# A change to a kernel

A Trainium2 kernel in Tile. Each change is traced through the code before it is run; then its result is given, and at the end why.

## The inputs

From the reference program:

~~~python
D_MODEL = 1024
BATCH = 1
SEQ = 256
DEPTH = 2
REL_BUCKETS = 32
REL_MAX_EXACT = 16
REL_MAX_DIST = 128
ATTN_HEADS = 8
GLA_HEADS = 4
GLA_DK = 64
GLA_DV = 128
GLA_RANK = 16
GLA_TAU = 16.0
GLA_CHUNK = 64
SWA_HEADS = ATTN_HEADS
SWA_KV_HEADS = 2
SWA_DH = 64
SWA_WINDOW = 128
MOBA_HEADS = ATTN_HEADS
MOBA_KV_HEADS = 2
MOBA_DH = 128
MOBA_BLOCK = 256
MOBA_TOPK = 3
MOBA_Q_CHUNK = 32
EPS = 1e-6
A_WIDTH = GLA_HEADS * GLA_DV
B_WIDTH = SWA_HEADS * SWA_DH
C_WIDTH = MOBA_HEADS * MOBA_DH
EVEN_WIDTH = A_WIDTH + B_WIDTH
EVEN_SPLITS = (GLA_HEADS * GLA_DK, GLA_HEADS * GLA_DK, A_WIDTH, GLA_RANK, A_WIDTH,
               B_WIDTH, SWA_KV_HEADS * SWA_DH, SWA_KV_HEADS * SWA_DH, B_WIDTH)
EVEN_COLS = 2832
ODD_SPLITS = (C_WIDTH, MOBA_KV_HEADS * MOBA_DH, MOBA_KV_HEADS * MOBA_DH, C_WIDTH)
ODD_COLS = 2560
N_EVEN = (DEPTH + 1) // 2
N_ODD = DEPTH // 2
PLE_DIM = 256
N_EVEN_2 = (DEPTH + 1) // 2
N_ODD_2 = DEPTH // 2
DA_HEADS = 4
DA_HEAD_DIM = 64
ROPE_THETA = 500000.0
def setup_inputs(seed=0):
    out = dict(first_inputs(seed))
    for name, value in second_inputs(seed + 1).items():
        if name != "x":
            out[name + "_2"] = value
    for name, value in third_inputs(seed + 2).items():
        if name != "x":
            out[name + "_3"] = value
    return out
def setup_inputs(seed=0):
    import zlib
    import numpy as np
    out = dict(_drawn_inputs(seed))
    spreads = {}
    factors = {'c_ln_b_2': 2.748,
     'attn_norm_g_3': 2.7,
     'mla_q_norm_g_3': 8.0,
     'mla_kv_norm_g_3': 8.0,
     'ffn_norm_g_3': 4.087,
     'final_norm_g_3': 2.979}
    for name, (base, spread) in spreads.items():
        noise = np.random.default_rng([zlib.crc32(name.encode()), seed]).standard_normal(out[name].shape)
        drawn = base * np.exp(spread * noise) if base else spread * noise
        out[name] = jnp.asarray(drawn.astype(out[name].dtype))
    for name, factor in factors.items():
        out[name] = (out[name] * factor).astype(out[name].dtype)
    return out
~~~

## The kernel

This version passes the check below. Parts that the changes do not touch are left out, as marked.

~~~python
import math
from contextlib import ExitStack, contextmanager
import numpy as np
import concourse.bass as bass
import concourse.tile as tile
from concourse import mybir
F32 = mybir.dt.float32
F32R = mybir.dt.float32r
I32 = mybir.dt.int32
U32 = mybir.dt.uint32
AF = mybir.ActivationFunctionType
ALU = mybir.AluOpType
AX = mybir.AxisListType
PSUM = bass.MemoryType.PSUM
DRAM = bass.MemoryType.DRAM
P = 128
D = 1024
NEG = -1.0e30
FF = 2816
NE = 8
EPS = 1e-6
PK_SPEC = [
    ("norm_gain0", 8), ("norm_gain1", 8), ("ln_mix0", 8), ("ln_mix1", 8), ("ln_ffn0", 8),
    ("ln_ffn1", 8), ("ln_ple0", 8), ("ln_ple1", 8), ("final_gain", 8), ("final_norm_2", 8), ("attn_norm", 8), ("ffn_norm", 8),
    ("gla_gain", 1), ("subln", 1), ("mla_q_norm", 2), ("mla_kv_norm", 1), ("gla_b_up", 2),
    ("conv_w", 12), ("b_s", 8), ("sinks", 8), ("lam", 256), ("rel_bias", 8), ("w_up", 256),
    ("router", 64),
]
PK_OFF = {}
_o = 0
for _n, _w in PK_SPEC:
    PK_OFF[_n] = (_o, _w)
    _o += _w
PK_W = _o
def pack_params(I):
    pk = np.zeros((P, PK_W), np.float32)
    def put(name, a):
        o, w = PK_OFF[name]
        assert a.shape[1] == w, name
        pk[:a.shape[0], o:o + w] = a
    def cols(v):
        return np.asarray(v, np.float32).reshape(-1, P).T
    for i in range(2):
        put(f"norm_gain{i}", cols(I["norm_gain"][i]))
        put(f"ln_mix{i}", cols(I["ln_mix_2"][i]))
        put(f"ln_ple{i}", cols(I["ln_ple_2"][i]))
        put(f"ln_ffn{i}", cols(I["ln_ffn_2"][i]))
    put("final_gain", cols(I["final_gain"]))
    put("final_norm_2", cols(I["final_norm_2"]))
    put("attn_norm", cols(I["attn_norm_g_3"][0]))
    put("ffn_norm", cols(I["ffn_norm_g_3"][0]))
    put("gla_gain", cols(I["gla_norm_gain"][0]))
    put("subln", cols(I["a_subln_2"][0]))
    put("mla_q_norm", cols(I["mla_q_norm_g_3"][0]))
    put("mla_kv_norm", cols(I["mla_kv_norm_g_3"][0]))
    put("gla_b_up", cols(I["gla_b_up"][0]))
    put("conv_w", I["a_conv_w_2"][0].reshape(4, P, 3).transpose(1, 0, 2).reshape(P, 12))
    put("b_s", I["c_b_s_2"][0].T)
    put("sinks", np.broadcast_to(I["swa_sinks"][0][None], (P, 8)))
    put("lam", np.broadcast_to(I["a_lambda_2"][0].reshape(1, 256), (P, 256)))
    put("rel_bias", I["rel_bias"])
    put("w_up", I["gla_w_up"][0])
    put("router", I["router_w_2"][0].reshape(8, P, 8).transpose(1, 0, 2).reshape(P, 64))
    return pk
def host_layout(I):
    return {
        "final_gain": I["final_gain"].reshape(1, D),
        "final_norm_2": I["final_norm_2"].reshape(1, D),
        "final_norm_g_3": I["final_norm_g_3"].reshape(1, D),
        "ln_ffn1": I["ln_ffn_2"][1:2],
        "c_ln_g_2": I["c_ln_g_2"].reshape(1, D),
        "c_ln_b_2": I["c_ln_b_2"].reshape(1, D),
        "c_w_sT": np.ascontiguousarray(I["c_w_s_2"][0].transpose(2, 0, 1)),
        "positions_2": np.ascontiguousarray(I["positions_2"].reshape(2, P).T),
    }
def t5_bucket(n):
    n = np.maximum(n, 0)
    nf = np.maximum(n, 1).astype(np.float32)
    large = 16 + (np.log(nf / np.float32(16)) / np.float32(math.log(8.0)) * np.float32(16)).astype(np.int32)
    large = np.minimum(large, 31)
    return np.where(n < 16, n, large)
CONSTS = {
    "ck": [("ident", 128), ("caus", 256), ("ones", 128), ("invf", 8)],
    "ce": [("gmask", 512), ("bd", 128), ("swap64", 128)],
    "cr": [("bk_onehot", 384), ("bk_mask", 384), ("wmask", 256)],
# ... lines 86 to 89 left out
C_OFF, C_W = {}, {}
# ... lines 91 to 96 left out
def constants():
    f = np.float32
    p = np.arange(P)
    C = {g: np.zeros((P, w), f) for g, w in C_W.items()}
    def put(name, a):
        g, o, w = C_OFF[name]
        C[g][:a.shape[0], o:o + w] = a
# ... lines 104 to 143 left out
    return C
class NextX:
    def __init__(s, k, g, row, tag, width, off):
        s.k, s.row, s.off = k, row, off
        s.pair = k.x_pair(tag, [P, 8, width])
        s.ssq = k.ts(8)
        if row is None:
            s.g = g
        else:
            s.grow = k.bcast(row)
            s.g = k.ts(8)
            k.nc.vector.tensor_tensor(out=s.g, in0=k.p(row), in1=g, op=ALU.mult)
    def half(s, i):
        k, nc, h = s.k, s.k.nc, s.k.h
        for cp in (2 * i, 2 * i + 1):
            ps = k.mm([P, 2, 256])
            for c in range(2):
                for t in range(2):
                    nc.tensor.transpose(ps[:, c, t * P:(t + 1) * P], h[:, t, (2 * cp + c) * P:(2 * cp + c + 1) * P], k.ident)
            for c in range(2):
                j = 2 * cp + c
                k.split_ps(s.pair[0][:, j, s.off:s.off + 256], s.pair[1][:, j, s.off:s.off + 256], ps[:, c], s.g[:, j:j + 1])
        cs = slice(512 * i, 512 * i + 512)
        for t in range(2):
            junk = k.t2([P, 512])
            nc.scalar.activation(junk, h[:, t, cs], AF.Square, accum_out=s.ssq[:, 2 * i + t:2 * i + t + 1])
            if s.row is not None:
                junk = k.t2([P, 512])
                nc.vector.tensor_tensor(out=junk, in0=h[:, t, cs], in1=s.grow[:, cs], op=ALU.mult)
                nc.scalar.activation(junk, junk, AF.Square, accum_out=s.ssq[:, 4 + 2 * i + t:5 + 2 * i + t])
    def end(s):
        k, nc = s.k, s.k.nc
        n = 2 if s.row is None else 4
        sq = s.ssq[:, :2 * n].rearrange("p (a b c) -> p a b c", b=2, c=2)
        m = k.ts(n)
        ms = k.ts(2) if s.row is None else k.cp.tile([P, 2], F32, name=k.nm("cp_"))
        mv = m.rearrange("p (a c) -> p a c", c=2)
        nc.vector.tensor_tensor(out=mv, in0=sq[:, :, 0], in1=sq[:, :, 1], op=ALU.add)
        nc.vector.tensor_scalar(ms, m[:, 0:2], 1.0 / D, EPS, op0=ALU.mult, op1=ALU.add)
        if s.row is None:
            s.r = k.rsqrt(ms, 2)
            return
        m2 = k.ts(2)
        nc.vector.tensor_scalar(m2, ms, EPS, None, op0=ALU.mult)
        for t in range(2):
            nc.vector.scalar_tensor_tensor(m2[:, t:t + 1], m[:, 2 + t:3 + t], 1.0 / D, m2[:, t:t + 1], op0=ALU.mult, op1=ALU.add)
        s.r = k.rsqrt(m2, 2)
        s.ms = ms
    def settle(s):
        k, nc, h = s.k, s.k.nc, s.k.h
        r1, grow = k.rsqrt(s.ms, 2), k.bcast(s.row)
        for t in range(2):
            nc.vector.scalar_tensor_tensor(h[:, t], h[:, t], r1[:, t:t + 1], grow, op0=ALU.mult, op1=ALU.mult)
class Last:
    def __init__(s, k):
        s.k = k
        s.ssq = k.ts(4)
        s.grow = k.bcast("final_norm_g_3")
    def half(s, i):
        k, nc, h = s.k, s.k.nc, s.k.h
        cs = slice(512 * i, 512 * i + 512)
        for t in range(2):
            junk = k.t2([P, 512])
            nc.scalar.activation(junk, h[:, t, cs], AF.Square, accum_out=s.ssq[:, 2 * i + t:2 * i + t + 1])
            nc.gpsimd.tensor_tensor(out=h[:, t, cs], in0=h[:, t, cs], in1=s.grow[:, cs], op=ALU.mult)
    def end(s):
        k, nc, h = s.k, s.k.nc, s.k.h
        ms = k.ts(2)
        nc.vector.tensor_tensor(out=ms, in0=s.ssq[:, 0:2], in1=s.ssq[:, 2:4], op=ALU.add)
        nc.vector.tensor_scalar(ms, ms, 1.0 / D, EPS, op0=ALU.mult, op1=ALU.add)
        r = k.rsqrt(ms, 2)
        out = k.A["out"].rearrange("(t p) d -> p t d", p=P)
        for i in range(2):
            cs = slice(512 * i, 512 * i + 512)
            for t in range(2):
                if t == 0:
                    nc.scalar.activation(h[:, t, cs], h[:, t, cs], AF.Copy, scale=r[:, t:t + 1])
                else:
                    nc.vector.tensor_scalar(h[:, t, cs], h[:, t, cs], r[:, t:t + 1], None, op0=ALU.mult)
                nc.sync.dma_start(out[:, t, cs], h[:, t, cs])
class RouterX:
    def __init__(s, k):
        s.k = k
        s.xT, s.hg = k.t8([P, 8, 256]), k.t8([P, 2, D])
        s.ssq = k.ts(4)
        s.grow = k.bcast("ln_ffn1")
        s.lg = k.mm([P, 2, 8])
        s.N = [a.rearrange("p a b -> p (a b)").rearrange("p (t d) -> p t d", t=2) for a in k.x_pair("X", [P, 8, 256])]
    def half(s, i):
        k, nc, h = s.k, s.k.nc, s.k.h
        g, rw = k.p("ln_ffn1"), k.p("router")
        for cp in (2 * i, 2 * i + 1):
            ps = k.mm([P, 2, 256])
            for c in range(2):
                for t in range(2):
                    nc.tensor.transpose(ps[:, c, t * P:(t + 1) * P], h[:, t, (2 * cp + c) * P:(2 * cp + c + 1) * P], k.ident)
            for c in range(2):
                j = 2 * cp + c
                if c == 0:
                    nc.scalar.activation(s.xT[:, j], ps[:, c], AF.Copy, scale=g[:, j:j + 1])
                else:
                    nc.vector.tensor_scalar(s.xT[:, j], ps[:, c], g[:, j:j + 1], None, op0=ALU.mult)
        for j in range(4 * i, 4 * i + 4):
            for t in range(2):
                nc.tensor.matmul(s.lg[:, t], lhsT=s.xT[:, j, t * P:(t + 1) * P], rhs=rw[:, 8 * j:8 * j + 8],
                                 start=(j == 0 and t == 0), stop=(j == 7), skip_group_check=True)
        cs = slice(512 * i, 512 * i + 512)
        for t in range(2):
            nc.gpsimd.tensor_tensor(out=s.hg[:, t, cs], in0=h[:, t, cs], in1=s.grow[:, cs], op=ALU.mult)
            k.split_sb(s.N[0][:, t, cs], s.N[1][:, t, cs], s.hg[:, t, cs])
            junk = k.t2([P, 512])
            nc.scalar.activation(junk, h[:, t, cs], AF.Square, accum_out=s.ssq[:, 2 * i + t:2 * i + t + 1])
    def end(s):
        k = s.k
        s.L = k.sm16()
        k.nc.vector.tensor_copy(s.L, s.lg)
class Spare:
    def __init__(s, k):
        s.k, s.n = k, 0
    def tile(s, shape, dt, tag, name):
        if s.n % 2 == 0:
            s.t = s.k.xp.tile([P, 2 * D], F32, tag="Y" + "hl"[s.n // 2 % 2], name=name)
        s.n += 1
        return s.t[:, :D] if s.n % 2 else s.t[:, D:]
class K:
    UE = 1056
    def __init__(s, ctx, tc, A):
        s.tc, s.nc, s.A = tc, tc.nc, A
        pool = lambda name, bufs, **kw: ctx.enter_context(tc.tile_pool(name=name, bufs=bufs, **kw))
        nc = s.nc
        s.n = 0
        s.cp = pool("cp", 1)
        s.NR, s.NH = 8, 4
        s.wr, s.wh, s.wl = pool("wr", s.NR), pool("wh", s.NH), pool("wl", s.NH)
        s.xp = pool("xp", 1)
        s.sm = pool("sm", 48)
        s.dp = pool("dp", 1, space=DRAM)
        s.ct = {}
        s.h = s.cp.tile([P, 2, D], F32, name="h")
        x = A["x"].rearrange("(t p) d -> p t d", p=P)
        ck = s.cp.tile([P, C_W["ck"]], F32, name="ck")
        s.ct["ck"] = ck
        nc.sync.dma_start(ck[:, :P], A["ck"][:, :P])
        for t in range(2):
            nc.sync.dma_start(s.h[:, t], x[:, t])
        s.pk = s.cp.tile([P, PK_W], F32, name="pk")
        nc.sync.dma_start(s.pk, A["pk"])
        nc.sync.dma_start(ck[:, P:], A["ck"][:, P:])
        s.ident = s.c("ident")
    @contextmanager
    def phase(s, name, b8=0, b4=0, b2=0, b1=0, raw=0, hl=0, ring=None, ps=(("mm", 4), ("acc", 2), ("fil", 2)), extra=()):
        with ExitStack() as st:
            pool = lambda nm, bufs, **kw: st.enter_context(
                s.tc.tile_pool(name=f"{name}_{nm}", bufs=bufs, reuse_waits="tile", **kw))
            s.b8 = pool("b8", b8) if b8 else None
            s.b4 = pool("b4", b4) if b4 else None
            s.b2 = pool("b2", b2) if b2 else None
            s.b1 = pool("b1", b1) if b1 else None
            s.one = pool("one", 1)
            mk = lambda base, n, nm, m: [base] * n + ([pool(nm, m)] * m if m else [])
            s.raws, s.his, s.los = mk(s.wr, s.NR, "xr", raw), mk(s.wh, s.NH, "xh", hl), mk(s.wl, s.NH, "xl", hl)
            if ring is not None:
                s.raws = s.raws + [ring[0]] * ring[1]
            s.nraw = s.nhl = 0
            s.psp = {t: pool(f"ps_{t}", n, space=PSUM) for t, n in ps}
            yield
    def consts(s, g):
        s.ct[g] = s.one.tile([P, C_W[g]], F32, name=s.nm(g))
        s.nc.sync.dma_start(s.ct[g], s.A[g])
    def c(s, name):
        g, o, w = C_OFF[name]
        return s.ct[g][:, o:o + w]
    def p(s, name):
        o, w = PK_OFF[name]
        return s.pk[:, o:o + w]
    def nm(s, b):
        s.n += 1
        return f"{b}{s.n}"
    def t8(s, shape, dt=F32):
        return s.b8.tile(shape, dt, tag="b8", name=s.nm("b8_"))
    def t4(s, shape, dt=F32):
        return s.b4.tile(shape, dt, tag="b4", name=s.nm("b4_"))
    def t2(s, shape, dt=F32):
        return s.b2.tile(shape, dt, tag="b2", name=s.nm("b2_"))
    def t1(s, shape, dt=F32):
        return s.one.tile(shape, dt, name=s.nm("one_"))
    def t1p(s, shape, dt=F32):
        return s.b1.tile(shape, dt, tag="b1", name=s.nm("b1_"))
    def ts(s, n=8, dt=F32):
        return s.sm.tile([P, n], dt, tag="sm", name=s.nm("sm_"))
    def sm16(s):
        return s.cp.tile([P, 2, 8], F32, name=s.nm("cp_"))
    def ps(s, tag, shape=(P, 512)):
        return s.psp[tag].tile(list(shape), F32, tag=tag, name=s.nm(tag))
    def mm(s, shape=(P, 512)):
        return s.ps("mm", shape)
    def acc(s, shape=(P, 512)):
        return s.ps("acc", shape)
    def x_pair(s, tag, shape):
        return tuple(s.xp.tile(shape, F32R, tag=f"{tag}{q}", name=s.nm(f"{tag}{q}_")) for q in "hl")
    def load(s, srcs, kper, n):
        m = kper * n
        raw = s.raws[s.nraw % len(s.raws)].tile([P, s.UE], F32, tag="raw", name=s.nm("raw"))
        s.nraw += 1
        v, o = raw[:, :m].rearrange("p (k n) -> p k n", k=kper), 0
        for src in srcs if isinstance(srcs, tuple) else (srcs,):
            w = src.shape[1]
            s.nc.sync.dma_start(v[:, :, o:o + w], src.rearrange("(k p) n -> p k n", p=P))
            o += w
        return raw, kper, n
    def split(s, raw, kper, n, pad=0):
        nc = s.nc
        m = kper * n
        i = s.nhl % len(s.his)
        s.nhl += 1
        hi = s.his[i].tile([P, s.UE], F32R, tag="hi", name=s.nm("hi"))
        lo = s.los[i].tile([P, s.UE], F32R, tag="lo", name=s.nm("lo"))
        if pad:
            nc.gpsimd.memset(hi[:, m:m + pad].bitcast(F32), 0.0)
            nc.gpsimd.memset(lo[:, m:m + pad].bitcast(F32), 0.0)
        nc.scalar.copy(hi[:, :m], raw[:, :m])
        nc.vector.tensor_tensor(out=lo[:, :m], in0=raw[:, :m], in1=hi[:, :m].bitcast(F32), op=ALU.subtract)
        if pad:
            return hi[:, :m + pad], lo[:, :m + pad]
        v = lambda t: t[:, :m].rearrange("p (k n) -> p k n", k=kper)
        return v(hi), v(lo)
    def pieces(s, W, k0, kc, c0, n):
        kper = max(1, min(kc, s.UE // n))
        return [(k, W[(k0 + k) * P:(k0 + min(k + kper, kc)) * P, c0:c0 + n], min(kper, kc - k)) for k in range(0, kc, kper)]
    def units(s, W, k0, kc, c0, n, pre=()):
        for i, (k, src, kp) in enumerate(s.pieces(W, k0, kc, c0, n)):
            raw = pre[i] if i < len(pre) else s.load(src, kp, n)
            hi, lo = s.split(*raw)
            for j in range(kp):
                yield k + j, hi[:, j], lo[:, j]
    def mm3(s, out, lh, ll, rh, rl, start, stop, skip=False):
        nc = s.nc
        nc.tensor.matmul(out, lhsT=lh, rhs=rh, start=start, stop=False, skip_group_check=skip)
        nc.tensor.matmul(out, lhsT=ll, rhs=rh, start=False, stop=False, skip_group_check=skip)
        nc.tensor.matmul(out, lhsT=lh, rhs=rl, start=False, stop=stop, skip_group_check=skip)
    def TS(s, W, kc, c0, n, xs, toks, outs, pre=()):
        xh, xl = xs
        for k, hi, lo in s.units(W, 0, kc, c0, n, pre):
            for i, o in enumerate(toks):
                s.mm3(outs[i], xh[:, k, o:o + P], xl[:, k, o:o + P], hi, lo, k == 0, k == kc - 1)
    def WS_mm(s, blocks, k, kc, hi, lo, xs, tok0, ntok, started):
        for o, co, bank in blocks:
            st = bank not in started
            started.add(bank)
            s.mm3(o, hi[:, co:co + P], lo[:, co:co + P], xs[0][:, k, tok0:tok0 + ntok], xs[1][:, k, tok0:tok0 + ntok],
                  st, k == kc - 1, True)
    def WS(s, W, kc, c0, n, xs, nblk, tok0=0, ntok=256, tag="fil"):
        per = 2 if ntok <= 256 else 1
        banks = [s.ps(tag, [P, 2, 256] if per == 2 else [P, ntok]) for _ in range(-(-nblk // per))]
        blocks = [(banks[j // per][:, j % per] if per == 2 else banks[j], j * P, j // per) for j in range(nblk)]
        started = set()
        for k, hi, lo in s.units(W, 0, kc, c0, n):
            s.WS_mm(blocks, k, kc, hi, lo, xs, tok0, ntok, started)
        return banks
    def rsqrt(s, ms, n, rows=P):
# ... lines 404 to 418 left out
        return y
    def next_x(s, g, row=None, tag="X", width=256, off=0):
        return NextX(s, g, row, tag, width, off)
    def split_ps(s, hi, lo, ps, scale):
        nc = s.nc
        if scale is None:
            nc.scalar.copy(hi, ps)
            nc.vector.tensor_tensor(out=lo, in0=ps, in1=hi.bitcast(F32), op=ALU.subtract)
        else:
            nc.scalar.activation(hi, ps, AF.Copy, scale=scale)
            nc.vector.scalar_tensor_tensor(lo, ps, scale, hi.bitcast(F32), op0=ALU.mult, op1=ALU.subtract)
    def split_sb(s, hi, lo, x):
        s.nc.scalar.copy(hi, x)
        s.nc.gpsimd.tensor_tensor(out=lo, in0=x, in1=hi.bitcast(F32), op=ALU.subtract)
    def spread(s, r, out=None):
        nc = s.nc
        dg, rb = s.t1([P, 2, P]), s.t1([P, 256]) if out is None else out
        ps = s.mm([P, 2, P])
        for t in range(2):
            nc.vector.tensor_scalar(dg[:, t], s.ident, r[:, t:t + 1], None, op0=ALU.mult)
        for t in range(2):
            nc.tensor.matmul(ps[:, t], lhsT=s.c("ones"), rhs=dg[:, t], start=(t == 0), stop=True, skip_group_check=True)
        nc.scalar.copy(rb, ps.rearrange("p a b -> p (a b)"))
        return rb
    def bc(s, rb, n=2):
        return rb[:, None, :].to_broadcast([P, n, rb.shape[1]])
    def bcast(s, name):
        t = s.t4([P, D])
        s.nc.sync.dma_start(t, s.A[name].to_broadcast([P, D]))
        return t
    def out_proj(s, W, ys, h, nx, tags=("fil", "acc")):
        for nb in range(2):
            o = [s.ps(tags[nb]) for _ in range(2)]
            s.TS(W, 8, nb * 512, 512, ys, [0, P], o)
            cs = slice(nb * 512, (nb + 1) * 512)
            for t in range(2):
                s.nc.vector.tensor_tensor(out=h[:, t, cs], in0=o[t], in1=h[:, t, cs], op=ALU.add)
            nx.half(nb)
        nx.end()
    def evac(s, i, out, ps):
        if i % 2 == 0:
            s.nc.scalar.copy(out, ps)
        else:
            s.nc.vector.tensor_copy(out, ps)
    def probs(s, q, k, add, heads, init, st, ns=(128, 256)):
        nc = s.nc
        mx, neg, sm = st
        E = [s.t2([P, 2, n]) for n in ns]
        c0 = 2 * heads[0]
# ... lines 468 to 483 left out
    def stats(s, nh):
        return [s.t1([P, 2 * nh]) for _ in range(3)]
    def probs_T(s, E0, E1, h):
        pt = s.mm([P, 3, 128])
        s.nc.tensor.transpose(pt[:, 0], E0, s.ident)
        s.nc.tensor.transpose(pt[:, 1], E1[:, :128], s.ident)
        s.nc.tensor.transpose(pt[:, 2], E1[:, 128:], s.ident)
        PT = s.t2([P, 3, 128])
        s.evac(h, PT, pt)
        return PT
    def ahead(s, n, first, second, depth=2):
        got = [first(i) for i in range(min(depth, n))]
        for i in range(n):
            if i + depth < n:
                got.append(first(i + depth))
            second(i, got[i])
    def attend(s, q, k, v, add, init, st, O, meta=None):
        nc = s.nc
        m = 0 if meta is None else 16
        def first(j):
            E = s.probs(q, k, add, (2 * j, 2 * j + 1), init, st, (128 + m, 256 + m))
            if m:
                for t in range(2):
                    nc.gpsimd.tensor_copy(meta[:, t, 2 * j:2 * j + 2], E[t][:, :, :m])
            return E
        def second(j, E):
            PT = [s.probs_T(E[0][:, i, m:], E[1][:, i, m:], i) for i in range(2)]
            for i in range(2):
                h = 2 * j + i
                nc.tensor.matmul(O[0][:, h], lhsT=PT[i][:, 0], rhs=v(h, 0), start=(h == 0), stop=False, skip_group_check=True)
                nc.tensor.matmul(O[1][:, h], lhsT=PT[i][:, 1], rhs=v(h, 0), start=(h == 0), stop=False, skip_group_check=True)
                nc.tensor.matmul(O[1][:, h], lhsT=PT[i][:, 2], rhs=v(h, 1), start=False, stop=False, skip_group_check=True)
        s.ahead(4, first, second)
    def by_head(s, r, t):
        return r.rearrange("p (j t i) -> p j t i", t=2, i=2)[:, :, t][:, :, :, None].to_broadcast([P, 4, 2, 64])
# ... lines 519 to 539 left out
    def tok_to_T(s, x, nblk, gain, Y, y0):
        for j in range(0, nblk, 2):
            ps = s.mm([P, 2, 256])
            for c in range(2):
                for t in range(2):
                    s.nc.tensor.transpose(ps[:, c, t * P:(t + 1) * P], x[:, t, (j + c) * P:(j + c + 1) * P], s.ident)
            s.split_ps(Y[0][:, y0 + j:y0 + j + 2], Y[1][:, y0 + j:y0 + j + 2], ps, gain)
    def rel_tables(s, Bm, Bs):
        nc = s.nc
        cr = s.t4([P, C_W["cr"]])
        s.ct["cr"] = cr
        nc.sync.dma_start(cr, s.A["cr"])
        ps = s.mm()
        nc.tensor.matmul(ps[:8, :384], lhsT=s.p("rel_bias")[:32, :8], rhs=s.c("bk_onehot")[:32], start=True, stop=True)
        rows = s.t2([8, 384])
        nc.vector.tensor_tensor(out=rows, in0=ps[:8, :384], in1=s.c("bk_mask")[:8], op=ALU.add)
        d0, d1 = s.dp.tile([8, 384], F32, name="relrows"), s.dp.tile([P, 8, 384], F32, name="relskew")
        nc.sync.dma_start(d0, rows)
        a = d0[:]
        nc.sync.dma_start(d1, bass.AP(tensor=a.tensor, offset=a.offset, ap=[[0, P], [384, 8], [1, 384]]))
        a = d1[:]
        nc.sync.dma_start(Bm, bass.AP(tensor=a.tensor, offset=a.offset + 127, ap=[[3071, P], [384, 8], [1, 256]]))
        nc.gpsimd.tensor_tensor(out=Bs, in0=Bm, in1=s.c("wmask")[:, None, :].to_broadcast([P, 8, 256]), op=ALU.add)
    def first_x(s, *a, **kw):
        if getattr(s, "x", None) is None:
            s.x = s.next_x(*a, **kw)
            s.x.half(0)
            s.x.half(1)
            s.x.end()
    def block1(s):
        with s.phase("b1", b8=4, b4=7, b2=12):
            s.first_x(s.p("norm_gain0"))
            s.even()
            s.odd()
    def even(s):
        nc, A = s.nc, s.A
        h = s.h
        W = A["w_in_even"][0]
        X = s.x.pair
        ad = s.mm()
        ag = [s.acc(), s.acc()]
        for k, hi, lo in s.units(W, 0, 8, 1024, 528):
            s.mm3(ad[:, :256], hi[:, :P], lo[:, :P], X[0][:, k], X[1][:, k], k == 0, k == 7)
            for t in range(2):
                s.mm3(ag[t], X[0][:, k, t * P:(t + 1) * P], X[1][:, k, t * P:(t + 1) * P], hi[:, 16:], lo[:, 16:], k == 0, k == 7)
        r = s.x.r
        rb = s.spread(r)
        s.consts("ce")
        adT = s.t2([P, 256])
        nc.vector.tensor_tensor(out=adT, in0=ad[:, :256], in1=rb, op=ALU.mult)
        rh = s.t1([P, 2])
        nc.vector.tensor_scalar(rh, r, 0.5, None, op0=ALU.mult)
        def gate(ps):
            g = s.t4([P, 2, 512])
            for t in range(2):
                nc.scalar.activation(g[:, t], ps[t], AF.Tanh, scale=rh[:, t:t + 1])
                nc.vector.scalar_tensor_tensor(g[:, t], g[:, t], 1.0, ps[t], op0=ALU.add, op1=ALU.mult)
            return g
# ... lines 598 to 663 left out
        S = s.t8([P, 2, 4, 256])
# ... lines 665 to 697 left out
        Y = s.x_pair("Y", [P, 8, 256])
        og = s.head_norm(ops, sg, rh)
        st = s.stats(8)
        O = [s.acc([P, 8, 64]) for _ in range(2)]
        half = lambda h_: slice(h_ % 2 * 64, h_ % 2 * 64 + 64)
# ... lines 703 to 728 left out
    def odd(s):
        nc, A = s.nc, s.A
        h = s.h
        W = A["w_in_odd"][0]
        X, r = s.x.pair, s.x.r
        kps, vp = s.mm([P, 2, 256]), s.acc([P, 2, 256])
        for k, hi, lo in s.units(W, 0, 8, 1024, 512):
            s.WS_mm([(kps[:, 0], 0, 0), (kps[:, 1], P, 0)], k, 8, hi, lo, X, 0, 256, set([0]) if k else set())
            for t in range(2):
                s.mm3(vp[:, t], X[0][:, k, t * P:(t + 1) * P], X[1][:, k, t * P:(t + 1) * P], hi[:, 256:], lo[:, 256:], k == 0 and t == 0, k == 7, True)
        rb = s.spread(r)
        kT, cv = s.t2([P, 2, 256]), s.t2([P, 2, 256])
        nc.vector.tensor_tensor(out=kT, in0=kps, in1=s.bc(rb), op=ALU.mult)
        for t in range(2):
            nc.scalar.activation(cv[:, t], vp[:, t], AF.Copy, scale=r[:, t:t + 1])
        qT = s.t8([P, 8, 256])
        for pn in range(2):
            for i, b in enumerate(s.WS(W, 8, pn * 512, 512, X, 4)):
                j = pn * 4 + 2 * i
                nc.vector.scalar_tensor_tensor(qT[:, j:j + 2], b, 128 ** -0.5, s.bc(rb), op0=ALU.mult, op1=ALU.mult)
        oT = s.t8([P, 8, 256])
        st = s.stats(8)
        rs = s.t1([P, 16])
        def first(j):
            return s.probs(lambda h_, t: qT[:, h_, t * P:(t + 1) * P], lambda h_, n: kT[:, h_ // 4, :n],
                           lambda h_, t: s.Bm[:, h_, 128 * (1 - t):], (2 * j, 2 * j + 1), lambda h_, t: -3.0e38, st)
        def second(j, E):
            nc.vector.reciprocal(rs[:, 4 * j:4 * j + 4], st[2][:, 4 * j:4 * j + 4])
            for t in range(2):
                for i in range(2):
                    c = 4 * j + 2 * t + i
                    if t == 0:
                        nc.scalar.activation(E[t][:, i], E[t][:, i], AF.Copy, scale=rs[:, c:c + 1])
                    else:
                        nc.vector.tensor_scalar(E[t][:, i], E[t][:, i], rs[:, c:c + 1], None, op0=ALU.mult)
            PT = [s.probs_T(E[0][:, i], E[1][:, i], i) for i in range(2)]
            o = s.acc([P, 2, 256])
            for i in range(2):
                vv = lambda c: cv[:, c, j // 2 * 128:j // 2 * 128 + 128]
                nc.tensor.matmul(o[:, i], lhsT=vv(0), rhs=PT[i][:, 0:2], start=(i == 0), stop=False, skip_group_check=True)
                nc.tensor.matmul(o[:, i, 128:], lhsT=vv(1), rhs=PT[i][:, 2], start=False, stop=True, skip_group_check=True)
            nc.scalar.activation(oT[:, 2 * j:2 * j + 2], o, AF.Copy, scale=0.5)
        s.ahead(4, first, second)
        gT = s.t8([P, 8, 256])
        for pn in range(2):
            for i, b in enumerate(s.WS(W, 8, 1536 + pn * 512, 512, X, 4)):
                g = gT[:, pn * 4 + 2 * i:pn * 4 + 2 * i + 2]
                nc.vector.tensor_tensor(out=g, in0=b, in1=s.bc(rb), op=ALU.mult)
                th = s.t2([P, 2, 256])
                nc.scalar.activation(th, g, AF.Tanh, scale=0.5)
                nc.vector.scalar_tensor_tensor(g, th, 1.0, g, op0=ALU.add, op1=ALU.mult)
        Y = s.x_pair("Y", [P, 8, 256])
        for i in range(4):
            cs = slice(2 * i, 2 * i + 2)
            nc.vector.tensor_tensor(out=oT[:, cs], in0=oT[:, cs], in1=gT[:, cs], op=ALU.mult)
            s.split_sb(Y[0][:, cs], Y[1][:, cs], oT[:, cs])
        s.x = s.next_x(s.p("ln_mix0"), "final_gain")
        s.out_proj(A["w_out_odd"][0], Y, h, s.x)
    def ffn(s, x, w1, w3, w2, h, nx, filler=None):
        nc = s.nc
        o = [[s.acc(), s.acc()] for _ in range(2)]
        pend = rb = None
        nblocks = FF // P
        groups = [(0, 2)] + [(g, 4) for g in range(2, nblocks, 4)]
        def second(g0, nblk, hp):
            end = g0 + nblk == nblocks
            us = s.units(w2, g0, nblk, 0, D)
            for group in ([list(us)] if end else [[u] for u in us]):
                for nb in range(2):
                    cs = slice(nb * 512, (nb + 1) * 512)
                    for k, hi, lo in group:
                        for t in range(2):
                            s.mm3(o[t][nb], hp[0][:, k, t * P:(t + 1) * P], hp[1][:, k, t * P:(t + 1) * P],
                                  hi[:, cs], lo[:, cs], g0 + k == 0, g0 + k == nblocks - 1)
                    if end:
                        for t in range(2):
                            nc.vector.scalar_tensor_tensor(h[:, t, cs], o[t][nb], x.r[:, t:t + 1], h[:, t, cs], op0=ALU.mult, op1=ALU.add)
                        nx.half(nb)
        for g0, nblk in groups:
            a = s.WS(w1, 8, g0 * P, nblk * P, x.pair, nblk, tag="mm")
            b = s.WS(w3, 8, g0 * P, nblk * P, x.pair, nblk, tag="mm")
            if rb is None:
                rb = s.spread(x.r)
                if filler is not None:
                    filler()
            hp = [s.t4([P, 4, 256], F32R) for _ in range(2)]
            for i in range(nblk // 2):
                sl, hd = s.t2([P, 2, 256]), s.t2([P, 2, 256])
                nc.vector.tensor_tensor(out=sl, in0=a[i], in1=s.bc(rb), op=ALU.mult)
# ... lines 818 to 823 left out
        second(*pend)
        nx.end()
    def ple_in(s, i, pool):
        pin = s.t2([P, 2, 256])
        s.nc.sync.dma_start(pin, s.A["p_2"][i, 0].rearrange("(t p) d -> p t d", p=P))
        pT = [pool([P, 2, 256], F32R) for _ in range(2)]
        s.tok_to_T(pin, 2, None, pT, 0)
        return pT
    def ple_pre(s, i, pT, pp, tag, nbs=(0, 1)):
        for nb in nbs:
            o = [s.ps(tag), s.ps(tag)]
            s.TS(s.A["ple_proj_2"][i], 2, nb * 512, 512, pT, [0, P], o)
            for t in range(2):
                s.evac(t, pp[:, t, nb * 512:(nb + 1) * 512], o[t])
    def ple(s, i, x, pp, nx, pre=((), ()), tags=("acc", "acc")):
        nc, A = s.nc, s.A
        h = s.h
        for nb in range(2):
            o = [s.ps(tags[nb]), s.ps(tags[nb])]
            s.TS(A["ple_gate_2"][i], 8, nb * 512, 512, x.pair, [0, P], o, pre[nb])
            cs = slice(nb * 512, (nb + 1) * 512)
            for t in range(2):
                g = s.t2([P, 512])
                nc.scalar.activation(g, o[t], AF.Sigmoid, scale=x.r[:, t:t + 1])
                nc.vector.tensor_tensor(out=g, in0=g, in1=pp[:, t, cs], op=ALU.mult)
                nc.vector.tensor_tensor(out=h[:, t, cs], in0=h[:, t, cs], in1=g, op=ALU.add)
            nx.half(nb)
        nx.end()
    def trig(s):
        nc = s.nc
        pi_ = s.t1([P, 2], I32)
        nc.sync.dma_start(pi_, s.A["positions_2"])
        pf = s.ts(2)
        nc.vector.tensor_copy(pf, pi_)
        ang, k, t, sn, cs = (s.t1([P, 16]) for _ in range(5))
# ... lines 859 to 863 left out
        for bits in (5, 13, 21, None):
            part = rest if bits is None else math.floor(rest * 2 ** bits) / 2 ** bits
            rest -= part
            nc.vector.scalar_tensor_tensor(ang, k, -part, ang, op0=ALU.mult, op1=ALU.add)
        nc.vector.tensor_scalar(ang, ang, 3.1415925, -3.1415925, op0=ALU.min, op1=ALU.max)
        nc.scalar.activation(sn, ang, AF.Sin)
# ... lines 870 to 873 left out
    def c0(s):
        nc, A = s.nc, s.A
        h = s.h
        W = A["a_w_in_2"][0]
        s.first_x(s.p("ln_mix0"), "final_gain")
        X, r = s.x.pair, s.x.r
        sn, cs = s.trig()
        lam, la, sub8 = s.ts(2), s.t1([P, 1]), s.t1([P, 1])
# ... lines 882 to 926 left out
        half = lambda m: slice(m % 2 * 64, m % 2 * 64 + 64)
        def first(hh):
            return s.probs(lambda m, t: qT[half(m), m // 2, t * P:(t + 1) * P], lambda m, n: kT[half(m), m // 2, :n],
                           lambda m, t: s.c("caus")[:, 128 * (1 - t):], (2 * hh, 2 * hh + 1), lambda m, t: -3.0e38, st)
        def second(hh, E):
# ... lines 932 to 938 left out
            PT = s.probs_T(E[0][:, 0], E[1][:, 0], hh)
# ... lines 940 to 945 left out
        Y = s.x_pair("Y", [P, 8, 256])
# ... lines 947 to 969 left out
    def block2a(s):
        with s.tc.tile_pool(name="b2a_pp", bufs=1) as ppp:
            pp = ppp.tile([P, 2, D], F32, name="pp")
            with s.phase("c0", b8=1, b4=9, b2=12):
                pT = s.ple_in(0, lambda shape, dt: ppp.tile(shape, dt, name=s.nm("pT")))
                s.c0()
                s.ple_pre(0, pT, pp, "acc", (0,))
            with s.phase("ffn0", b4=6, b2=8, raw=4, hl=2, ps=(("mm", 4), ("acc", 4))):
                nx = s.next_x(s.p("ln_ple0"), tag="Y")
                s.ffn(s.x, s.A["ffn_w1_2"][0], s.A["ffn_w3_2"][0], s.A["ffn_w2_2"][0], s.h, nx, lambda: s.ple_pre(0, pT, pp, "mm", (1,)))
                s.x = s.next_x(s.p("ln_mix1"))
                s.ple(0, nx, pp, s.x)
    def block2b(s):
        with s.tc.tile_pool(name="b2b_xr", bufs=9) as ring, s.tc.tile_pool(name="b2b_pp", bufs=1) as ppp:
            pp = ppp.tile([P, 2, D], F32, name="pp")
            with s.phase("gm", b8=2, b4=4, b2=4, ring=(ring, 9)):
                pT = s.ple_in(1, lambda shape, dt: ppp.tile(shape, dt, name=s.nm("pT")))
# ... lines 987 to 994 left out
    def gm(s, pT, pp):
        nc, A = s.nc, s.A
# ... lines 997 to 1000 left out
        W = A["c_w_in_2"][0]
# ... lines 1002 to 1029 left out
        Y = s.x_pair("Y", [P, 8, 256])
# ... lines 1031 to 1046 left out
        nc, A, tc = s.nc, s.A, s.tc
# ... lines 1048 to 1098 left out
        pre = [[s.load(src, kp, 512) for _, src, kp in s.pieces(w, 0, 8, nb * 512, 512)] for nb in range(2)]
# ... lines 1100 to 1110 left out
    def experts(s, N, rR, pos, Am, gt, rest=None):
        X, slots = s.gather(N, pos, Am, 0)
        if rest is not None:
            rest()
        pend = None
        for e in range(NE):
            nxt = []
            r, GT = slots(rR)
            pend = s.expert(e, X, r, GT, gt, pend, (lambda e=e: nxt.append(s.gather(N, pos, Am, e + 1))) if e + 1 < NE else None)
            if nxt:
                X, slots = nxt[0]
        pend[1](pend[0]())
    def gather(s, N, pos, Am, e):
        nc = s.nc
        G = s.t1p([P, 256], F32R)
# ... lines 1126 to 1128 left out
        X = [s.t4([P, 8, 128], F32R) for _ in range(2)]
# ... lines 1130 to 1136 left out
        def slots(rR):
            ps, r, GT = s.mm([P, 258]), s.ts(1), s.t1p([P, 256], F32R)
            for t in range(2):
                nc.tensor.transpose(ps[:, t * P:(t + 1) * P], G[:, t * P:(t + 1) * P].bitcast(F32), s.ident)
            for t in range(2):
                nc.tensor.matmul(ps[:, 256:258], lhsT=G[:, t * P:(t + 1) * P], rhs=rR[:, t], start=(t == 0), stop=(t == 1), skip_group_check=True)
            nc.vector.tensor_reduce(r, ps[:, 256:258], axis=AX.X, op=ALU.add)
            nc.scalar.copy(GT, ps[:, :256])
            return r, GT
        return X, slots
    def expert(s, e, X, r, GT, gt, prev, mid):
        nc, A, h = s.nc, s.A, s.h
# ... lines 1149 to 1151 left out
        def turn(nblk, hd):
            ps = s.mm([P, 4, 128])
            for c in range(nblk):
                nc.tensor.transpose(ps[:, c], hd[:, c * P:(c + 1) * P], s.ident)
            hp = [s.t2([P, 4, 128], F32R) for _ in range(2)]
            s.split_ps(hp[0][:, :nblk], hp[1][:, :nblk], ps[:, :nblk], None)
            return hp
# ... lines 1159 to 1191 left out
        return pend
    def rope_T(s, ps, ct, st, perm, out, scale=1.0):
        nc = s.nc
        m, n = ps.shape[1], ps.shape[2]
        a, b = s.t2([P, m, n]), s.t2([P, m, n])
        bc = lambda x: x[:, None, :].to_broadcast([P, m, n])
        nc.vector.scalar_tensor_tensor(b, ps, scale, bc(st), op0=ALU.mult, op1=ALU.mult)
        nc.vector.scalar_tensor_tensor(a, ps, scale, bc(ct), op0=ALU.mult, op1=ALU.mult)
        o = s.mm([P, m, n])
        nc.tensor.matmul(o, lhsT=perm, rhs=b, start=True, stop=True)
        nc.vector.tensor_tensor(out=out, in0=a, in1=o, op=ALU.add)
    def rope_tok(s, e, x, c, sn, outs=None):
        rows, g, half = x.shape[0], x.shape[1], x.shape[2] // 2
        xv = x.rearrange("p g (a d) -> p g a d", a=2)
        tt = s.t2([P, 2, g, 2, half])
        xc, xs = (tt[:rows, q] for q in range(2))
        for z, u in ((xc, c), (xs, sn)):
            e.tensor_tensor(out=z, in0=xv, in1=u[:, :, None, :].to_broadcast([rows, g, 2, half]), op=ALU.mult)
        for o in outs or (x,):
            e.tensor_tensor(out=o[:, :, :half], in0=xc[:, :, 0], in1=xs[:, :, 1], op=ALU.subtract)
            e.tensor_tensor(out=o[:, :, half:], in0=xc[:, :, 1], in1=xs[:, :, 0], op=ALU.add)
    def attn3(s, q, k, V, Vm, add, Y, y0):
        nc = s.nc
# ... lines 1215 to 1219 left out
        O = [s.acc([P, 8, 64]) for _ in range(2)]
# ... lines 1221 to 1229 left out
        for t in range(2):
            nc.tensor.matmul(O[t], lhsT=mT[:, t], rhs=Vb, start=False, stop=True, skip_group_check=True)
            nc.vector.tensor_tensor(out=og[:, t].rearrange("p (j i d) -> p j i d", i=2, d=64),
                                    in0=O[t].rearrange("p (j i) d -> p j i d", i=2), in1=s.by_head(r, t), op=ALU.mult)
        s.tok_to_T(og, 4, None, Y, y0)
    def block3(s):
        with s.phase("b3", b8=3, b4=7, b2=10):
            s.mix3()
        with s.phase("ffn3", b4=6, b2=8, raw=5, hl=3, ps=(("mm", 4), ("acc", 4))):
            s.ffn(s.x, s.A["w_gate_3"][0], s.A["w_up_3"][0], s.A["w_down_3"][0], s.h, Last(s))
    def x3(s):
        nc, A = s.nc, s.A
        s.x = s.next_x(s.p("attn_norm"), "final_norm_2", width=272, off=16)
        X = s.x.pair
        mt = s.t4([16, D])
        nc.sync.dma_start(mt, A["meta_tokens_3"])
        mq, ssq, ms = s.t4([16, D]), s.ts(1), s.ts(1)
        nc.scalar.activation(mq, mt, AF.Square, accum_out=ssq[:16])
        nc.vector.tensor_scalar(ms[:16], ssq[:16], 1.0 / D, EPS, op0=ALU.mult, op1=ALU.add)
        rm = s.rsqrt(ms[:16], 1, 16)
        nc.vector.tensor_scalar(mt, mt, rm, None, op0=ALU.mult)
        mps = s.mm([P, 8, 16])
        for k in range(8):
            nc.tensor.transpose(mps[:, k], mt[:, k * P:(k + 1) * P], s.ident[:16, :16])
        mg = s.t2([P, 8, 16])
        nc.vector.tensor_tensor(out=mg, in0=mps, in1=s.p("attn_norm")[:, :, None].to_broadcast([P, 8, 16]), op=ALU.mult)
        s.split_sb(X[0][:, :, 0:16], X[1][:, :, 0:16], mg)
    def mix3(s):
        nc, A = s.nc, s.A
        h = s.h
        s.consts("c3")
        W = A["w_in_3"][0]
        c3 = s.c
        TOK = [0, 16, 144]
        if getattr(s, "x", None) is None:
            s.x3()
            s.x.half(0)
            s.x.half(1)
            s.x.end()
        X, r = s.x.pair, s.x.r
        f, fm = [s.ps("fil", [P, 488]) for _ in range(2)], s.mm([16, 224])
        for k in range(0, 8, 2):
            rows = slice(k * P, (k + 2) * P)
            hi, lo = s.split(*s.load((W[rows, 0:416], W[rows, 2464:2536]), 2, 488))
            for i in range(2):
                kk = k + i
                for t in range(2):
                    o = TOK[1 + t]
                    s.mm3(f[t], X[0][:, kk, o:o + P], X[1][:, kk, o:o + P], hi[:, i], lo[:, i], kk == 0, kk == 7)
                s.mm3(fm, X[0][:, kk, :16], X[1][:, kk, :16], hi[:, i, 256:480], lo[:, i, 256:480], kk == 0, kk == 7)
        rb = s.t1([P, 272])
        nc.gpsimd.memset(rb[:, :16], 1.0)
# ... lines 1282 to 1285 left out
        Y = s.x_pair("Y", [P, 8, 256])
# ... lines 1287 to 1368 left out
        (_, hi, lo), = s.units(A["w_ukv_3"][0], 0, 1, 0, 1024)
# ... lines 1370 to 1420 left out
        half = lambda h_: slice(h_ % 2 * 64, h_ % 2 * 64 + 64)
# ... lines 1422 to 1425 left out
def build(tc, A, phases):
    with ExitStack() as ctx:
        k = K(ctx, tc, A)
        for ph in phases:
            getattr(k, ph)()
PHASES = ("block1", "block2a", "block2b", "block3")
DIRECT = ("w_in_even", "w_out_even", "w_in_odd", "w_out_odd", "p_2", "a_w_in_2", "a_w_out_2", "ffn_w1_2", "ffn_w3_2",
          "ffn_w2_2", "c_w_in_2", "c_w_out_2", "moe_w1_2", "moe_w3_2", "moe_w2_2", "ple_gate_2", "ple_proj_2",
          "meta_tokens_3", "w_in_3", "w_uq_3", "w_ukv_3", "w_o_3", "w_gate_3", "w_up_3", "w_down_3")
def kernel(**inputs):
    import concourse.bacc as _bacc
    from concourse.bass_utils import run_bass_kernel_spmd as _run
    I = {k: np.asarray(v) for k, v in inputs.items()}
# ... lines 1439 to 1444 left out
    arrays, A = {}, {}
    for name, a in host.items():
        a = np.ascontiguousarray(a)
        arrays[f"in_{name}_dram"] = a
        A[name] = nc.dram_tensor(f"in_{name}_dram", a.shape, mybir.dt.from_np(a.dtype), kind="ExternalInput").ap()
    A["out"] = nc.dram_tensor("out_0_dram", (256, D), F32, kind="ExternalOutput").ap()
# ... lines 1451 to 1455 left out
~~~

## The check

Each version is built for the chip and then run in the instruction-level simulator with its race detector on. The run must end, and the outputs must be finite and agree with the reference within bounds. A version can fail by a data race, a semaphore race, a deadlock, NaN or inf, wrong values, a read of memory that it has not written, or a refusal by the build. The simulator fills memory that was never written with NaN and refuses most reads of bytes that still belong to an earlier tile. Tile gives a tile its slot at its first write; tiles of one tag take their slots in the order in which the code first writes them, while other ready work may be reordered; a deadlock over slots is found when the kernel is built.

## Change 1, to the kernel above

~~~diff
--- before.py
+++ after.py
@@ -32,6 +32,7 @@
     PK_OFF[_n] = (_o, _w)
     _o += _w
 PK_W = _o
+PK_1 = PK_OFF["lam"][0]
 def pack_params(I):
     pk = np.zeros((P, PK_W), np.float32)
     def put(name, a):
@@ -153,7 +154,7 @@
             s.grow = k.bcast(row)
             s.g = k.ts(8)
             k.nc.vector.tensor_tensor(out=s.g, in0=k.p(row), in1=g, op=ALU.mult)
-    def half(s, i):
+    def half(s, i, squares=True):
         k, nc, h = s.k, s.k.nc, s.k.h
         for cp in (2 * i, 2 * i + 1):
             ps = k.mm([P, 2, 256])
@@ -163,6 +164,10 @@
             for c in range(2):
                 j = 2 * cp + c
                 k.split_ps(s.pair[0][:, j, s.off:s.off + 256], s.pair[1][:, j, s.off:s.off + 256], ps[:, c], s.g[:, j:j + 1])
+        if squares:
+            s.squares(i)
+    def squares(s, i):
+        k, nc, h = s.k, s.k.nc, s.k.h
         cs = slice(512 * i, 512 * i + 512)
         for t in range(2):
             junk = k.t2([P, 512])
@@ -284,12 +289,18 @@
         ck = s.cp.tile([P, C_W["ck"]], F32, name="ck")
         s.ct["ck"] = ck
         nc.sync.dma_start(ck[:, :P], A["ck"][:, :P])
-        for t in range(2):
-            nc.sync.dma_start(s.h[:, t], x[:, t])
+        for i in range(2):
+            for t in range(2):
+                nc.sync.dma_start(s.h[:, t, 512 * i:512 * i + 512], x[:, t, 512 * i:512 * i + 512])
         s.pk = s.cp.tile([P, PK_W], F32, name="pk")
-        nc.sync.dma_start(s.pk, A["pk"])
-        nc.sync.dma_start(ck[:, P:], A["ck"][:, P:])
+        nc.sync.dma_start(s.pk[:, :PK_1], A["pk"][:, :PK_1])
         s.ident = s.c("ident")
+        s.later = True
+    def tables(s):
+        if s.later:
+            s.nc.sync.dma_start(s.ct["ck"][:, P:], s.A["ck"][:, P:])
+            s.nc.sync.dma_start(s.pk[:, PK_1:], s.A["pk"][:, PK_1:])
+            s.later = False
     @contextmanager
     def phase(s, name, b8=0, b4=0, b2=0, b1=0, raw=0, hl=0, ring=None, ps=(("mm", 4), ("acc", 2), ("fil", 2)), extra=()):
         with ExitStack() as st:
@@ -371,11 +382,13 @@
         kper = max(1, min(kc, s.UE // n))
         return [(k, W[(k0 + k) * P:(k0 + min(k + kper, kc)) * P, c0:c0 + n], min(kper, kc - k)) for k in range(0, kc, kper)]
     def units(s, W, k0, kc, c0, n, pre=()):
+        for part in s.parts(W, k0, kc, c0, n, pre):
+            yield from part
+    def parts(s, W, k0, kc, c0, n, pre=()):
         for i, (k, src, kp) in enumerate(s.pieces(W, k0, kc, c0, n)):
             raw = pre[i] if i < len(pre) else s.load(src, kp, n)
             hi, lo = s.split(*raw)
-            for j in range(kp):
-                yield k + j, hi[:, j], lo[:, j]
+            yield [(k + j, hi[:, j], lo[:, j]) for j in range(kp)]
     def mm3(s, out, lh, ll, rh, rl, start, stop, skip=False):
         nc = s.nc
         nc.tensor.matmul(out, lhsT=lh, rhs=rh, start=start, stop=False, skip_group_check=skip)
@@ -383,9 +396,10 @@
         nc.tensor.matmul(out, lhsT=lh, rhs=rl, start=False, stop=stop, skip_group_check=skip)
     def TS(s, W, kc, c0, n, xs, toks, outs, pre=()):
         xh, xl = xs
-        for k, hi, lo in s.units(W, 0, kc, c0, n, pre):
+        for part in s.parts(W, 0, kc, c0, n, pre):
             for i, o in enumerate(toks):
-                s.mm3(outs[i], xh[:, k, o:o + P], xl[:, k, o:o + P], hi, lo, k == 0, k == kc - 1)
+                for k, hi, lo in part:
+                    s.mm3(outs[i], xh[:, k, o:o + P], xl[:, k, o:o + P], hi, lo, k == 0, k == kc - 1)
     def WS_mm(s, blocks, k, kc, hi, lo, xs, tok0, ntok, started):
         for o, co, bank in blocks:
             st = bank not in started
@@ -566,9 +580,12 @@
             s.x.half(0)
             s.x.half(1)
             s.x.end()
+            s.tables()
     def block1(s):
         with s.phase("b1", b8=4, b4=7, b2=12):
-            s.first_x(s.p("norm_gain0"))
+            s.x = s.next_x(s.p("norm_gain0"))
+            s.x.half(0, False)
+            s.x.half(1, False)
             s.even()
             s.odd()
     def even(s):
@@ -582,6 +599,10 @@
             s.mm3(ad[:, :256], hi[:, :P], lo[:, :P], X[0][:, k], X[1][:, k], k == 0, k == 7)
             for t in range(2):
                 s.mm3(ag[t], X[0][:, k, t * P:(t + 1) * P], X[1][:, k, t * P:(t + 1) * P], hi[:, 16:], lo[:, 16:], k == 0, k == 7)
+        s.tables()
+        for i in range(2):
+            s.x.squares(i)
+        s.x.end()
         r = s.x.r
         rb = s.spread(r)
         s.consts("ce")
@@ -796,12 +817,11 @@
             for group in ([list(us)] if end else [[u] for u in us]):
                 for nb in range(2):
                     cs = slice(nb * 512, (nb + 1) * 512)
-                    for k, hi, lo in group:
-                        for t in range(2):
+                    for t in range(2):
+                        for k, hi, lo in group:
                             s.mm3(o[t][nb], hp[0][:, k, t * P:(t + 1) * P], hp[1][:, k, t * P:(t + 1) * P],
                                   hi[:, cs], lo[:, cs], g0 + k == 0, g0 + k == nblocks - 1)
-                    if end:
-                        for t in range(2):
+                        if end:
                             nc.vector.scalar_tensor_tensor(h[:, t, cs], o[t][nb], x.r[:, t:t + 1], h[:, t, cs], op0=ALU.mult, op1=ALU.add)
                         nx.half(nb)
         for g0, nblk in groups:
@@ -1262,6 +1282,7 @@
         c3 = s.c
         TOK = [0, 16, 144]
         if getattr(s, "x", None) is None:
+            s.tables()
             s.x3()
             s.x.half(0)
             s.x.half(1)
~~~

### Trace

1. Hunks in order.
 - `PK_1 = PK_OFF["lam"][0]` is a column boundary inside `pk`.
 - `NextX.half` gains a `squares` flag, and its Square code moves into `squares(i)` (`b2` junk, `ssq` columns).
 - `K.__init__` loads `h` in four pieces and only the first part of `pk`.
 - `tables()` loads `ck[:, P:]` and `pk[:, PK_1:]`.
 - `units` is rebuilt on `parts`. `TS` loops part, then token block, then k.
 - `first_x`, `even` and `mix3` place the `tables()` calls. `even` also runs `squares` and `end` after its first matmuls.
 - `ffn.second` swaps the t and k loops and moves `if end:` into the t loop, touching `o[t][nb]`, `h` and `nx`.

2. Deferred columns: is any read before its write?
 - Columns before `lam` (norm gains, conv, b_s, sinks) arrive in `__init__`. The deferred ones are `lam`, `rel_bias`, `w_up` and `router`.
 - In `block1`, `half(0, False)` and `half(1, False)` read `ident`, which is `ck[:, :P]`, and `norm_gain0`. Both are loaded in `__init__`.
 - `spread` reads `ones`, after `s.tables()` in `even`.
 - Other phases meet `later == False`. If `c0` or `mix3` ran first, `first_x` or `mix3` would call `tables()`.
 - The body of `rsqrt` is left out, but its only early call is in `s.x.end()`, also after `tables()`. This closes.

3. Split squares in `even`.
 - `squares(0)` writes `ssq[:, 0:2]` and `squares(1)` writes `ssq[:, 2:4]`. `end` with n = 2 reads `ssq[:, :4]`, all written.
 - `r = s.x.r` comes after `s.x.end()`.
 - The matmuls before that use only `X`, whose blocks 0..7 are filled by the two halves.
 - `squares` reads `h`, which nothing changes in between. The junk tiles rotate in `b2` = 12. This closes.

4. `parts` and `TS`.
 - For n = 512, `kper = 1056 // 512 = 2`, so the parts are k = 0,1 up to 6,7.
 - In the first part, bank 0 gets k = 0 with `start`, then k = 1. Bank 1 then does the same. The middle parts add, and the last part stops at k = 7 in each bank.
 - The banks are separate tiles, so each `start` clears only its own bank. The Trainium skill's PSUM page puts the zero region at one 2 KiB bank.
 - `units` yields the same triples through `yield from`. This closes.

5. `ffn.second`, read by indentation. After the hunk the body is `for t in range(2):` holding three siblings: `for k, hi, lo in group:`, `if end:` with the residual add under it, and `nx.half(nb)`. The last line is unchanged at 24 columns. Before, `if end:` stood at 20 columns and owned that line. Now `if end:` itself stands at 24 and owns only the add. `nx.half(nb)` therefore runs for every group, every `nb` and every `t`, end or not.

6. Call counts.
 - `nblocks = 22`, and the groups are (0,2), (2,4), (6,4), (10,4), (14,4) and (18,4).
 - The first five give 18 single-unit groups, so 18 × 2 × 2 = 72 early calls, 36 for each `nb`.
 - The last group gives one group × 2 × 2 = 4 calls, two for each `nb`.
 - The call site in lines 818 to 823 is partly left out, but `second(*pend)` follows the loop, and the accumulation over k = 0..21 requires every block to pass through `second`.

7. Does repetition hurt `ffn0`, where `nx` is a `NextX` with tag "Y"?
 - `half` reads `h` and overwrites `pair` and `ssq`. The accumulator output is never seeded, so it is an overwrite.
 - At the end with nb = 0, t = 0, `half(0)` sees an old `h[:, 1]`. At t = 1 it runs again after both adds. nb = 1 is alike. The final contents are right.
 - Each call takes `mm` tiles, released by `split_ps`. The `acc` banks holding `o` are a different tag. No slot cycle appears in the printed lines. `ffn0` is only slower.

8. Does repetition hurt `ffn3`, where `nx` is `Last(s)`?
 - `Last.half` runs `nc.gpsimd.tensor_tensor(out=h[:, t, cs], in0=h[:, t, cs], in1=s.grow[:, cs], op=ALU.mult)` for both t. It is in place, so it is not idempotent.
 - After the 36 early calls each half of `h` holds h·g^36, where g is `final_norm_g_3`. Only then is the FFN output added.
 - The two end calls take it to g^38. The Squares kept in `ssq` are those of the second end call, over about h·g^37.
 - All these accesses are visible to Tile, which orders them. The fault is therefore arithmetic and arises on every schedule.

9. Finite or not?
 - `setup_inputs` multiplies `final_norm_g_3` by 2.979. The base draw is not printed; a norm gain near 1 is the natural reading.
 - 2.979^37 is about 3.5e17, and its square about 1.2e35.
 - Summed over 512 columns this gives about 6e37 times the mean of h². The sum of two halves in `end` gives about 1.2e38 times that mean.
 - The fp32 limit is 3.4e38, so any token with mean h² above about 2.75 yields inf in `ssq` or in `ms`.
 - `h` is normalised in block 3 by `settle` with `final_norm_2` and then gains the attention output. A mean above 2.75 on at least one of 256 tokens is likely.
 - A spread in g raises it sharply: a gain 20% higher in one column contributes about 7e5 times more through the 74th power.
 - Were everything to stay finite, the FFN contribution would be lost beneath h·g^36, and the outputs would be wrong.

10. Operands and space. The new DMAs slice `pk`, `ck` and `h` identically on both sides, and no pool grows. The four `h` pieces cover columns 0..1023 for both t. Nothing else turns up.

11. Forecast. The certain fault is `nx.half(nb)` having slipped out of `if end:`, which makes `Last.half` scale `h` by its gain 38 times in block 3. With gains near 3 the squares are expected to pass the fp32 range, so inf, and possibly NaN after it, should turn up before any comparison of values. Finite wrong values are the runner-up, should `h` stay small and the gains uniform.

Verdict before the run: it produces NaN or inf (chance of passing: 2 in 100).

### Result

The version produced NaN or inf.

~~~text
NonfiniteError: dt.float32@h_75_set+1024:[[2048, 128], [1, 512]]_acted has 1 nonfinite elements, 0.00152587890625%
~~~

## Trying a fix

Steps 5 and 8 found it. `h_75` at `+1024` with `[1, 512]` is `h[:, 1, 0:512]`, the operand of `Last.half(0)`'s Square. One of 128 × 512 elements is the printed 0.0015%. A repair must run `nx.half(nb)` only at `end`, once per `nb`, after both adds.

~~~diff
--- before.py
+++ after.py
@@ -824,4 +824,5 @@
                         if end:
                             nc.vector.scalar_tensor_tensor(h[:, t, cs], o[t][nb], x.r[:, t:t + 1], h[:, t, cs], op0=ALU.mult, op1=ALU.add)
+                    if end:
                         nx.half(nb)
         for g0, nblk in groups:
~~~

`Last.half` now runs twice in all, once for each half of `h`, so the gain enters once and the squares stay small. The swapped t and k loops remain, and each `o[t][nb]` still accumulates k = 0 to 21 in order. No tile or pool is added. The remaining risk is a fault elsewhere in the change that the nonfinite value hid, in the deferred tables or the late squares; the printed lines show none. Chance of passing: 94 in 100.

The patched version passed the check.

The run confirms that guarding `nx.half(nb)` with `end` removes the nonfinite value, and it showed no second fault in the deferred tables or late squares. It tests no hunk alone, and the patched version was not run on a chip. The patch cures the fault and gives up no part of the change; the swapped t and k loops stay. That the message's operand belongs to `Last.half(0)` is likely, not shown: `NextX.half` squares slices of `h` too.

## Why change 1 failed

The deciding rule is the code's block structure: a line belongs to the block that its indentation gives it, and an unchanged line can lose its owner when the `if` above it moves inward. Before the change `if end:` at the `nb` level owned `nx.half(nb)`, so an update in place ran once for each half. A chip would be harmed too, since the same instructions apply the gain repeatedly; not run.

The trace in hindsight. The forecast was right. Step 5 decided it, by indentation; step 6's counts and step 8's compounding recount correctly.

Step 9 put the overflow in sums, "yields inf in `ssq` or in `ms`". As a sufficient condition its arithmetic holds, but the message counts one bad element, so likely a single square overflowed first, needing a magnitude near 1.8e19.

The result settles the doubt between inf and finite wrong values. Step 9's gain base and the call of `settle` rested on unprinted lines. Step 6 used the partly left-out call of `second`. Step 7's "so it is an overwrite" for the accumulator is borne out by the patched version, which passed: `ssq` is never seeded, and adding onto what its slot held, NaN in a slot never written before, would have spoiled the sums.

To carry over. When loops are swapped and an `if` moves inward, check by indentation which unchanged lines it still owns, and count the calls of any that update a buffer in place, as `Last.half` does.
